# Sparse, pooled and memory attention block with a routed expert feed-forward

A Trainium2 kernel in raw Bass, and a series of changes to it. Each change is traced through the code, then its result is given.

Each engine runs its own program, and semaphores written by hand are what order one engine against another. The sync queue streams weight chunks into the six slots of `raw`, each with a `landed` semaphore, and reloads a slot once the last job that uses the old chunk is computed. The tensor engine runs jobs in PSUM banks: `start` waits for the bank's `free` count, the last matmul raises `full`, and the scalar or vector engine that empties the bank raises `free`. For the experts, the scalar engine writes each chunk's high part to `whi`, GpSimd or the vector engine writes the low part to `wlo`, and the tensor engine multiplies the gathered tokens or their activations with both and scatters the results into banks 0 to 3. Thirty-two experts run in pairs, one pair per loop trip and the last pair after the loop, with more rounds of 64 slots where needed, before the final norm and the store.

## The inputs

The reference program's inputs, by name, type and shape:

~~~text
x: float32 [1, 256, 1024]
mem: float32 [1, 256, 1024]
norm_mix: float32 [1, 1024]
norm_mem: float32 [1, 1024]
w_in: float32 [1, 1024, 4888]
cmp_pos: float32 [1, 2, 32, 64]
cmp_w1: float32 [1, 2, 32, 64, 64]
cmp_w2: float32 [1, 2, 64, 64]
w_pool: float32 [1, 4, 64, 64]
pool_scale: float32 [1, 256]
w_mem_kv: float32 [1, 1024, 512]
w_up_nsa: float32 [1, 512, 1024]
w_up_pool: float32 [1, 256, 1024]
w_up_mem: float32 [1, 256, 1024]
w_out: float32 [1, 1024, 1024]
norm_ffn: float32 [1, 1024]
w_router: float32 [1, 1024, 32]
b_router: float32 [1, 32]
w_gate_up: float32 [1, 32, 1024, 2048]
b_gate_up: float32 [1, 32, 2048]
w_down: float32 [1, 32, 1024, 1024]
b_down: float32 [1, 32, 1024]
norm_final: float32 [1024]
~~~

## The kernel

This version passes the check below. Parts that the changes do not touch are left out, as marked.

~~~python
from contextlib import ExitStack
import numpy as np
import concourse.bass as bass
from concourse import mybir
F32 = mybir.dt.float32
F32R = mybir.dt.float32r
BF16 = mybir.dt.bfloat16
I32 = mybir.dt.int32
U32 = mybir.dt.uint32
ALU = mybir.AluOpType
ACT = mybir.ActivationFunctionType
AX = mybir.AxisListType.X
P = 128
D = 1024
T = 256
KD = D // P
NT = T // P
HD = 64
HEADS = 8
GROUPS = 2
MEM_HEADS = 4
SCALE = HD ** -0.5
CMP_BLOCK, CMP_STRIDE = 32, 16
HALF = CMP_BLOCK // 2
NC = (T - CMP_BLOCK) // CMP_STRIDE + 1
CP = 32
POOL_WINDOWS = (2, 4, 8, 16)
PAD = 16
EPS = 1e-5
NEG = -1e30
TINY = 1e-30
LIMIT, ALPHA = 7.0, 1.702
NE = 32
FF = 1024
TOPK = 4
SLOTS = 64
ROUNDS = T // SLOTS
NCOL = ROUNDS * NE
Q0, KV0, NG0, PO0, QM0, MG0 = 0, 512, 1280, 1304, 1560, 1816
NGATE = 3 * HEADS
CONSTS = {}
# ... lines 42 to 49 left out
NCONST = _lay_out()
NF = CONSTS["b_ident"][0]
def constants():
    c = np.zeros((P, NCONST), np.float32)
    def put(name, a):
        lo, hi = CONSTS[name]
        c[:, lo:hi] = np.asarray(a, np.float32).reshape(P, hi - lo)
# ... lines 57 to 74 left out
    put("slot", np.tile(np.arange(P) % SLOTS, (P, 1)))
    put("iota", np.tile(np.arange(NE), (P, 1)))
# ... lines 77 to 85 left out
UNITS = [("nsa", h, v) for h in range(HEADS) for v in range(2)] + [("mem", h, 0) for h in range(MEM_HEADS)]
NU = len(UNITS)
NMG = 24
def fillers(u):
    return range(NMG * u // NU, NMG * (u + 1) // NU)
CHUNKS = [(w, kh) for w in ("q", "kv1", "kv2", "pq", "memkv") for kh in range(2)]
CHUNKS += [(f"mg{j}", kh) for j in range(6) for kh in range(2)]
CHUNKS += [("upn", 0), ("uppm", 0), ("upn", 1), ("uppm", 1)]
CHUNKS += [("out", i) for i in range(4)]
RAW = 6
EXPERT_CHUNKS = 12
SPLIT = 4
POOL_LO = (2, 6, 10)
def lo_step(i):
    mine = [c for c in range(EXPERT_CHUNKS) if (c in POOL_LO) == (i in POOL_LO)]
    return i in POOL_LO, mine.index(i), len(mine)
RING = (0, 1, RAW, RAW + 1, 2, 3, 4, 5)
assert len(CHUNKS) % RAW == 0 and 2 * EXPERT_CHUNKS % len(RING) == 0 and EXPERT_CHUNKS % SPLIT == 0
def job_order():
    jobs, turn = [], [0]
    def work(*names):
        for n in names:
            jobs.append((n, 2 + turn[0] % 6))
            turn[0] += 1
    work("vec", "xT0", "xT1", "xT2", "xT3", "qA", "qB", "kcv", "ksw", "vsw", "mT0", "mT1", "mT2", "mT3",
# ... lines 111 to 127 left out
def pair_of(u):
    kind, h, _ = UNITS[u]
    return h // 2 + (4 if kind == "mem" else 0)
def first_of_pair(u):
    return UNITS[u][1] % 2 == 0 and UNITS[u][2] == 0
def last_of_pair(u):
    return UNITS[u][1] % 2 == 1 and UNITS[u][2] == (UNITS[u][0] == "nsa")
def spans(kind):
    return [(0, T), (T, 2 * T)] if kind == "mem" else [(0, P), (P, P + T)]
def transposed(kind):
    if kind == "mem":
        return [(t * T + k * P, k * T + t * P) for k in range(2) for t in range(NT)]
    return [(0, 0), (P, P), (2 * P, 2 * P)]
LAST_USE = {"q": "qB", "kv1": "vsw", "kv2": "ng", "pq": "qm", "memkv": "vm"}
# ... lines 142 to 156 left out
JOBS, BANK_USES = job_table()
def build(nc, ins, out):
    with ExitStack() as ctx:
        sb = lambda name, shape, dt=F32: ctx.enter_context(nc.sbuf_tensor(name, shape, dt))
        sem = lambda name: ctx.enter_context(nc.semaphore(name))
        raw = sb("raw", [P, RAW, 4, 512])
        cst = sb("cst", [P, NF])
        cb = sb("cb", [P, NCONST - NF], BF16)
        hpart = sb("hpart", [P, 3, NT, D], BF16)
        cbT = sb("cbT", [NE, T])
        bdn = sb("bdn", [NE, D])
        bparts = sb("bparts", [96, 2 * FF], BF16)
        pos = sb("pos", [P, NT, NCOL])
        wgt = sb("wgt", [P, NT, NCOL])
        rounds = sb("rounds", [1, 1], I32)
        comb = sb("comb", [P, NT, NE])
        rtm = sb("rtm", [P, NT, NE])
        cntb = sb("cntb", [1, 8])
        stat = sb("stat", [P, 16])
        def const(name):
            lo, hi = CONSTS[name]
            return cb[:, lo - NF:hi - NF] if lo >= NF else cst[:, lo:hi]
        with ExitStack() as early:
            se = lambda name, shape, dt=F32: early.enter_context(nc.sbuf_tensor(name, shape, dt))
            sigw = se("sigw", [P, 24 * T])
            cstage = se("cstage", [P, NCONST - NF])
            prow = se("prow", [HALF, 2, P])
            vcol = se("vcol", [P, 96])
            w2 = se("w2", [HD, 2, HD])
            kswap = se("kswap", [P, 2, T])
            wpbd = se("wpbd", [P, 2, P])
# ... lines 188 to 257 left out
        ps = ctx.enter_context(nc.psum_tensor("ps", [P, 8, 512], F32))
# ... lines 259 to 283 left out
        def start(eng, name):
            bank, use = JOBS[name]
            if use:
                eng.wait_ge(free[bank], use)
            return ps[:, bank, :]
        def computed(eng, name):
            bank, use = JOBS[name]
            eng.wait_ge(full[bank], use + 1)
            return ps[:, bank, :]
        def taken(eng, name):
            bank, use = JOBS[name]
            eng.wait_ge(free[bank], use + 1)
        def full_of(name):
            return full[JOBS[name][0]]
        def free_of(name):
            return free[JOBS[name][0]]
        counts, chunk_at, arrived_at = [0] * RAW, {}, {}
# ... lines 301 to 304 left out
        landed_before = counts + [0] * (len(RING) - RAW)
        def arrived(eng, w, i):
            c = chunk_at[(w, i)]
            eng.wait_ge(landed[c % RAW], arrived_at[(w, i)])
            return raw[:, c % RAW]
# ... lines 310 to 329 left out
        def ring_slot(par, i):
            s = RING[(EXPERT_CHUNKS * par + i) % len(RING)]
            return s, raw[:, s] if s < RAW else raw2[:, s - RAW]
# ... lines 333 to 337 left out
        def split(eng, n, i):
            by_pool, at, per_expert = lo_step(i)
            eng.wait_ge(e_lo[by_pool], n * per_expert + (at + 1))
        def y_out(t):
            return raw[:, t, 0:2, :].rearrange("p a b -> p (a b)")
        block = ctx.enter_context(nc.Block())
        @block.sync
        def _(sp):
            sources = {"kv1": (KV0, 512), "kv2": (KV0 + 512, NG0 + NGATE - KV0 - 512), "pq": (PO0, 512)}
            sources.update({f"mg{j}": (MG0 + 512 * j, 512) for j in range(6)})
            for t in range(NT):
                sp.dma_start(x_sb[:, t, :], x_d[:, t, :]).then_inc(s_x[t], 16)
            for c, (w, i) in enumerate(CHUNKS):
                s = c % RAW
                if (w, i) == ("kv1", 0):
                    sp.dma_start(mem_sb[:, :, :], mem_d).then_inc(s_mem, 16)
                if c >= RAW:
                    computed(sp, last_use(*CHUNKS[c - RAW]))
                if w in sources:
                    c0, n = sources[w]
                    sp.dma_start(raw[:, s, :, 0:n], w_in[:, 4 * i:4 * i + 4, c0:c0 + n]).then_inc(landed[s], 16)
                elif w == "q":
                    for k in range(4):
                        for g in range(GROUPS):
                            dst = raw[:, s, k].rearrange("p (h g d) -> p h g d", h=4, g=GROUPS)[:, :, g]
                            c0 = Q0 + 4 * HD * g
                            src = w_in[:, 4 * i + k, c0:c0 + 4 * HD].rearrange("p (h d) -> p h d", h=4)
                            sp.dma_start(dst, src).then_inc(landed[s], 16)
                elif w == "memkv":
                    sp.dma_start(raw[:, s], w_memkv[:, 4 * i:4 * i + 4, :]).then_inc(landed[s], 16)
                elif w == "upn":
                    sp.dma_start(raw[:, s], w_upn[:, :, 512 * i:512 * i + 512]).then_inc(landed[s], 16)
                elif w == "uppm":
                    sp.dma_start(raw[:, s, 0:2], w_upp[:, :, 512 * i:512 * i + 512]).then_inc(landed[s], 16)
                    sp.dma_start(raw[:, s, 2:4], w_upm[:, :, 512 * i:512 * i + 512]).then_inc(landed[s], 16)
                else:
                    k, col = 4 * (i % 2), 512 * (i // 2)
                    sp.dma_start(raw[:, s], w_o[:, k:k + 4, col:col + 512]).then_inc(landed[s], 16)
            def load(n, par, i):
                s, dst = ring_slot(par, i)
                sp.dma_start(dst, expert_chunk(n if isinstance(n, int) else n % NE, i)).then_inc(landed[s], 16)
            def load_expert(n, par):
                for i in range(EXPERT_CHUNKS):
                    if i < len(RING):
                        by_pool, at, per_expert = lo_step(i - len(RING) + EXPERT_CHUNKS)
                        sp.wait_ge(e_lo[by_pool], n * per_expert + (at + 1 - per_expert))
                    else:
                        split(sp, n, i - len(RING))
                    load(n, par, i)
            for i in range(EXPERT_CHUNKS):
# ... lines 388 to 392 left out
                else:
                    sp.wait_ge(s_mrg, 4)
                load(0, 0, i)
            sp.wait_ge(s_rounds, 1)
            more_rounds = sp.value_load(rounds[0:1, 0:1], min_val=0, max_val=ROUNDS - 1)
            with sp.Fori(0, more_rounds * (NE // 2) + (NE // 2 - 1)) as i:
# ... lines 399 to 401 left out
            for t in range(NT):
                sp.wait_ge(s_fin, t + 1)
                sp.dma_start(out_d[:, t, :], y_out(t)).then_inc(s_out, 16)
            sp.wait_ge(s_out, 16 * NT)
        @block.tensor
        def _(pe):
            ident = const("ident")
            b_ident = const("b_ident")
            def project(name, parts):
                o = start(pe, name)
                for j, (w, lhs) in enumerate(parts):
                    for k in range(KD):
                        m = pe.matmul(o[:, j * T:(j + 1) * T], lhs(arrived(pe, w, k // 4), k % 4), xT[:, k, :],
                                      start=(k == 0), stop=(k == KD - 1), skip_group_check=True)
                m.then_inc(full_of(name), 1)
            pe.wait_ge(s_const, 16)
            pe.wait_ge(s_vec, 16 * 4)
            o = start(pe, "vec")
            pe.transpose(o[:, 0:18], vrow[:, :], ident[0:18, 0:18])
            for i in range(2):
                m = pe.transpose(o[:, 32 + HALF * i:32 + HALF * (i + 1)], prow[:, i], ident[0:HALF, 0:HALF])
            m.then_inc(full_of("vec"), 1)
            def transposes(prefix, src, ready, count):
                pe.wait_ge(ready, count)
                for j in range(4):
                    o = start(pe, f"{prefix}{j}")
                    for kk in range(2):
                        for t in range(NT):
                            k = 2 * j + kk
                            m = pe.transpose(o[:, kk * T + t * P:kk * T + t * P + P], src[:, t, k * P:(k + 1) * P], ident)
                    m.then_inc(full_of(f"{prefix}{j}"), 1)
            transposes("xT", xn, s_xn, 2)
            for j in range(4):
                taken(pe, f"xT{j}")
            cols = lambda c: (lambda w, k: w[:, k, c:c + P])
            project("qA", [("q", cols(0)), ("q", cols(P))])
            project("qB", [("q", cols(2 * P)), ("q", cols(3 * P))])
            project("kcv", [("kv1", cols(0)), ("kv1", cols(P))])
            project("ksw", [("kv1", cols(2 * P)), ("kv2", cols(0))])
            o = start(pe, "vsw")
            for t in range(NT):
                for v, (w, c) in enumerate((("kv1", 3 * P), ("kv2", P))):
                    for k in range(KD):
                        m = pe.matmul(o[:, (2 * t + v) * P:(2 * t + v + 1) * P], xT[:, k, t * P:(t + 1) * P],
                                      arrived(pe, w, k // 4)[:, k % 4, c:c + P],
                                      start=(k == 0), stop=(k == KD - 1), skip_group_check=True)
            m.then_inc(full_of("vsw"), 1)
            transposes("mT", mem_sb, s_xn, 4)
            o = start(pe, "ng")
            for t in range(NT):
                for k in range(KD):
                    m = pe.matmul(o[:, t * NGATE:(t + 1) * NGATE], xT[:, k, t * P:(t + 1) * P],
                                  arrived(pe, "kv2", k // 4)[:, k % 4, 2 * P:2 * P + NGATE],
                                  start=(k == 0), stop=(k == KD - 1), skip_group_check=True)
            m.then_inc(full_of("ng"), 1)
            for name, src, job in (("swA", qraw[:, 0:2], "qA"), ("swB", qraw[:, 2:4], "qB"), ("swk", kraw[:, :], "ksw")):
                taken(pe, job)
                o = start(pe, name)
                m = pe.matmul(o[:, :], const("swap"), src.rearrange("p a t -> p (a t)"), start=True, stop=True)
                m.then_inc(full_of(name), 1)
            project("pool", [("pq", cols(0)), ("pq", cols(P))])
            project("qm", [("pq", cols(2 * P)), ("pq", cols(3 * P))])
            o = start(pe, "hid")
            pe.wait_ge(s_cmp, 16 * 5)
            for i in range(2):
                pe.wait_ge(s_blk, 2 * i + 2)
                for l in range(HALF):
                    m = pe.matmul(o[0:HD, GROUPS * NC * i:GROUPS * NC * (i + 1)], w1[:, i, l, :],
                                  blk[:, i, l].rearrange("p g n -> p (g n)"),
                                  start=(l == 0), stop=(l == HALF - 1), skip_group_check=True)
            m.then_inc(full_of("hid"), 1)
            for j in range(4):
                taken(pe, f"mT{j}")
            o = start(pe, "km")
            for j in range(2):
                for k in range(KD):
                    m = pe.matmul(o[:, j * T:(j + 1) * T], arrived(pe, "memkv", k // 4)[:, k % 4, j * P:(j + 1) * P],
                                  memT[:, k, :], start=(k == 0), stop=(k == KD - 1), skip_group_check=True)
            m.then_inc(full_of("km"), 1)
            pe.wait_ge(s_hid, 1)
            o = start(pe, "kcvc")
# ... lines 483 to 485 left out
            for g in range(GROUPS):
                m = pe.matmul(o[:, P + HD * g:P + HD * (g + 1)], hrep[:, g].rearrange("p a n -> p (a n)"), w2[:, 1, :],
                              start=True, stop=True, skip_group_check=True)
            m.then_inc(full_of("kcvc"), 1)
            o = start(pe, "vm")
            for t in range(NT):
                for k in range(KD):
                    m = pe.matmul(o[:, t * T:(t + 1) * T], memT[:, k, t * P:(t + 1) * P],
                                  arrived(pe, "memkv", k // 4)[:, k % 4, T:2 * T],
                                  start=(k == 0), stop=(k == KD - 1), skip_group_check=True)
            m.then_inc(full_of("vm"), 1)
            pe.wait_ge(s_z, 1)
            pe.wait_ge(s_pw, 16 * 4)
            pe.wait_ge(s_zeros, 1)
            o = start(pe, "zp")
            for j in range(2):
                m = pe.matmul(o[:, j * T:(j + 1) * T], wpbd[:, j, :], zt[:, j, :], start=True, stop=True,
                              skip_group_check=True)
            m.then_inc(full_of("zp"), 1)
            taken(pe, "kcvc")
            pe.wait_ge(s_cb, 1)
            for t in range(NT):
                for g in range(GROUPS):
# ... lines 509 to 511 left out
                    for h in range(4):
                        pe.matmul(o[:, 16 * h:16 * h + NC], qraw[rows, h, t * P:(t + 1) * P], kc[rows, 0:NC],
                                  start=True, stop=False, skip_group_check=True)
                        m = pe.matmul(o[:, 16 * h:16 * h + NC], b_ident, const("b_cmp")[:, t * NC:(t + 1) * NC],
                                      start=False, stop=True, skip_group_check=True)
                    m.then_inc(full_of(name), 1)
            def scores(u):
                kind, h, v = UNITS[u]
# ... lines 520 to 684 left out
            def scatter(n, parity, t):
                pe.wait_ge(e_yc, n + 1)
                for b in (2 * t, 2 * t + 1):
                    m = pe.matmul(ps[:, b, :], scat[:, parity, t * P:(t + 1) * P],
                                  y_sb[:, 512 * (b % 2):512 * (b % 2) + 512], start=False, stop=True, skip_group_check=True)
                m.then_inc(e_sc, 1)
            def expert(n, par, last):
                X, Y = ((4, 5), (6, 7)) if par == 0 else ((6, 7), (4, 5))
                banks = (X[0], X[1], Y[0], Y[1])
                def passes(i, stationary, bank, first):
                    k0 = 4 * (i % 2) if i < 8 else 4 * ((i - 8) // 2)
                    split(pe, n, i)
                    for w in (whi, wlo):
                        for k in range(4):
                            m = pe.matmul(ps[:, bank, :], stationary[:, k0 + k, :], w[:, i % SPLIT, k, :],
                                          start=(first and w is whi and k == 0), stop=True, skip_group_check=True)
                    m.then_inc(e_mul, 1)
                for q in range(4):
                    if q == 0:
                        pe.wait_ge(e_trl, 2 * n + 1)
                        pe.wait_ge(e_bs, n + 1)
                        pe.wait_ge(e_gah, n + 1)
                        pe.wait_ge(e_gal, n + 1)
                    if q == 1:
                        pe.wait_ge(e_gur, 4 * n + 1)
                    if q == 2:
                        pe.wait_ge(e_yc, n + 1)
                    col = (0, FF, 512, FF + 512)[q]
                    pe.matmul(ps[:, banks[q], :], bsel[:, par, :], bparts[:, col:col + 512], start=True, stop=False,
                              skip_group_check=True)
                    for i in (2 * q, 2 * q + 1):
                        passes(i, xe[:, par], banks[q], False)
                    if q == 2:
                        turn_act(n, 0, X[0], True)
                        if not last:
                            pe.wait_ge(e_gur, 4 * n + 3)
                            gather(n + 1, X[1])
                scatter(n, 1 - par, 0)
                pe.wait_ge(e_trl, 2 * n + 2)
                pe.wait_ge(e_st, n + 2)
                passes(8, aT, X[0], True)
                if last:
                    pe.wait_ge(e_gur, 4 * n + 3)
                else:
                    pe.wait_ge(e_gah, n + 2)
                    pe.wait_ge(e_gal, n + 2)
                passes(9, aT, X[1], True)
                if last:
                    scatter(n, 1 - par, 1)
                turn_act(n, 1, Y[0], False)
                if not last:
                    scatter(n, 1 - par, 1)
                pe.wait_ge(e_trl, 2 * n + 3)
                passes(10, aT, X[0], False)
                passes(11, aT, X[1], False)
# ... lines 740 to 746 left out
                expert(i * 2 + 1, 1, False)
            taken(pe, "cbT")
            pe.wait_ge(s_bdn, 16)
            for b in range(4):
                pe.matmul(ps[:, b, :], cbT[:, (b // 2) * P:(b // 2 + 1) * P], bdn[:, 512 * (b % 2):512 * (b % 2) + 512],
                          start=False, stop=True, skip_group_check=True)
            expert(more_rounds * NE + (NE - 2), 0, False)
            expert(more_rounds * NE + (NE - 1), 1, True)
            for t in range(NT):
                scatter(more_rounds * NE + NE, 1, t)
        @block.scalar
        def _(act):
            act.dma_start(cst[:, :], ins["consts"][:, 0:NF]).then_inc(s_const, 16)
            act.dma_start(vrow[0:8, :], ins["norm_mix"][0].rearrange("(k p) -> k p", p=P)).then_inc(s_vec, 16)
            act.dma_start(vrow[8:16, :], ins["norm_mem"][0].rearrange("(k p) -> k p", p=P)).then_inc(s_vec, 16)
            act.dma_start(vrow[16:18, :], ins["pool_scale"][0].rearrange("(k p) -> k p", p=P)).then_inc(s_vec, 16)
            act.dma_start(prow[:, :, :], ins["cmp_pos"][0].rearrange("i (l a) d -> l i (a d)", a=2)).then_inc(s_vec, 16)
            def sumsq(src, junk, t, count):
                act.activation(junk, src, ACT.Square, accum_out=stat[:, t:t + 1]).then_inc(s_ss, 1)
                act.wait_ge(s_ss, count)
            def deviation(count, lo, cols=(0, NT)):
                act.wait_ge(s_var, count)
                a = stat[:, lo + 2 + cols[0]:lo + 2 + cols[1]]
                act.activation(a, a, ACT.Sqrt).then_inc(s_sd, 1)
            def take(name, dst, o=None, **kw):
                o = computed(act, name) if o is None else o
                act.activation(dst, o, kw.pop("func", ACT.Copy), **kw).then_inc(free_of(name), 1)
            for t in range(NT):
                act.wait_ge(s_x[t], 16)
                sumsq(x_sb[:, t, :], xn[:, t, :], t, t + 1)
            deviation(1, 0)
            o = computed(act, "vec")
            act.activation(vcol[:, 0:18], o[:, 0:18], ACT.Copy)
            take("vec", vcol[:, 32:32 + CMP_BLOCK], o[:, 32:32 + CMP_BLOCK])
            act.wait_ge(s_mem, 16)
            for t in range(NT):
                sumsq(mem_sb[:, t, :], bufM[:, t * D:(t + 1) * D], 4 + t, t + 3)
            deviation(2, 4)
            take("qA", qraw[:, 0:2].rearrange("p a t -> p (a t)"))
            take("qB", qraw[:, 2:4].rearrange("p a t -> p (a t)"))
            o = computed(act, "kcv")
            act.activation(kcv[:, :].rearrange("p a t -> p (a t)"), o, ACT.Copy)
            act.activation(kswap[HD:P].rearrange("p a t -> p (a t)"), o[0:HD], ACT.Copy)
            take("kcv", kswap[0:HD].rearrange("p a t -> p (a t)"), o[HD:P])
            take("ksw", kraw[:, :].rearrange("p a t -> p (a t)"))
            take("vsw", vnat[:, :].rearrange("p t v d -> p (t v d)"))
            o = computed(act, "ng")
            take("ng", gates[:, :].rearrange("p t n -> p (t n)"), o[:, 0:NT * NGATE], func=ACT.Exp, scale=-1.0)
            o = computed(act, "pool")
            take("pool", pb[0][:, :, PAD:], o[:, :].rearrange("p (a t) -> p a t", a=2))
            take("qm", qm[:, :].rearrange("p a t -> p (a t)"))
            o = computed(act, "hid")
            act.activation(hide[:, :, :].rearrange("p i n -> p (i n)"), o[0:HD, 0:2 * GROUPS * NC], ACT.Exp,
                           scale=-1.0).then_inc(s_hexp, 1)
            take("km", km[:, :].rearrange("p a t -> p (a t)"))
            take("vm", vm[:, :].rearrange("p a t -> p (a t)"))
# ... lines 803 to 806 left out
            pcv = pc[:, :, :, :].rearrange("p t h n -> p (t h) n")[:, :, 0:NC]
            act.activation(pcv, pcv, ACT.Exp, scale=SCALE).then_inc(s_ce, 1)
            def unit_exp(u):
                act.wait_ge(s_nm, u + 1)
                o = ps[:, JOBS[f"S{u}"][0], :]
                for t, (a, b) in enumerate(spans(UNITS[u][0])):
                    m = act.activation(pbuf[:, u % 3, a:b], o[:, a:b], ACT.Exp, bias=us[:, u % 3, 2 + t:3 + t],
                                       scale=SCALE, accum_out=us[:, u % 3, 4 + t:5 + t])
                m.then_inc(free_of(f"S{u}"), 1)
            def take_pair(u):
                pair = pair_of(u)
                o = computed(act, f"o{pair}")
                dst = onsa[:, pair, :] if pair < 4 else omem[:, pair - 4, :]
                take(f"o{pair}", dst, o[:, 0:T])
# ... lines 821 to 835 left out
            def first_hi(i):
                chunk_landed(act, 0, 0, i)
                act.activation(whi[:, i], ring_slot(0, i)[1], ACT.Copy).then_inc(e_hi, 1)
            act.wait_ge(s_mrg, 4)
            for i in range(SPLIT):
                first_hi(i)
            def next_part(part, t):
                if part:
                    act.wait_ge(s_rest, NT * (part - 1) + t + 1)
                src = bufM if part else bufB
                act.activation(hpart[:, part, t, :], src[:, t * D:(t + 1) * D], ACT.Copy).then_inc(s_part, 1)
            for t in range(NT):
                computed(act, f"acc{2 * t}")
                computed(act, f"acc{2 * t + 1}")
                sumsq(ps[:, 2 * t:2 * t + 2, :].rearrange("p b n -> p (b n)"), h2[:, t, :], 8 + t, t + 5)
                deviation(3 + t, 8, (t, t + 1))
                act.wait_ge(s_h2, t + 1)
                next_part(0, t)
            def router_exp(t):
                act.wait_ge(s_rv, t + 1)
                act.activation(ex4[:, t, 0:TOPK], top[:, t, 0:TOPK], ACT.Exp, bias=ex4[:, t, 5:6],
                               accum_out=ex4[:, t, 4:5]).then_inc(s_re, 1)
            next_part(1, 0)
            router_exp(0)
            next_part(1, 1)
            next_part(2, 0)
            router_exp(1)
            next_part(2, 1)
# ... lines 864 to 868 left out
            for signal in (e_yc, e_st):
                act.sem_inc(signal, 1)
            act.dma_start(gfin[:, :], ins["norm_final"].partition_broadcast(P)).then_inc(s_gf, 16)
            def tokens_hi(n, par, bank):
                act.wait_ge(e_ga, n + 1)
                act.activation(xe[:, par, :, 0:SLOTS], ps[:, bank, :].rearrange("p (k s) -> p k s", s=SLOTS),
                               ACT.Copy).then_inc(e_gah, 1)
            def expert(n, par, last):
                X, Y = ((4, 5), (6, 7)) if par == 0 else ((6, 7), (4, 5))
                banks = (X[0], X[1], Y[0], Y[1])
                more = lambda i: i + SPLIT < EXPERT_CHUNKS or not last
                def ahead(i):
                    if more(i):
                        act.wait_ge(e_mul, n * EXPERT_CHUNKS + (i + 1))
                        c = i + SPLIT
                        chunk_landed(act, n, par, c)
                        act.activation(whi[:, c % SPLIT], ring_slot(par, c)[1], ACT.Copy).then_inc(e_hi, 1)
                def low_rows(q):
                    act.wait_ge(e_mul, n * EXPERT_CHUNKS + (2 * q + 2))
                    act.activation((glow, ulow)[q % 2][:, :], ps[SLOTS:P, banks[q], :], ACT.Copy).then_inc(e_low, 1)
                def sigmoid(b):
                    act.wait_ge(e_gm, n * 2 + (b + 1))
                    act.activation(s_sb[:, :], g_sb[:, :], ACT.Sigmoid, scale=ALPHA).then_inc(e_sg, 1)
                def act_hi(b, bank):
                    act.wait_ge(e_tr, n * 2 + (b + 1))
                    act.activation(aT[:, 4 * b:4 * b + 4, 0:SLOTS],
                                   ps[:, bank, 0:4 * SLOTS].rearrange("p (k s) -> p k s", s=SLOTS),
                                   ACT.Copy).then_inc(e_trh, 1)
                ahead(0)
                low_rows(0)
                ahead(1)
                ahead(2)
                sigmoid(0)
                low_rows(1)
                ahead(3)
                ahead(4)
                act.wait_ge(e_tr, n * 2 + 1)
                act.activation(scat[:, par, :], ps[:, X[0], T:2 * T], ACT.Copy).then_inc(e_st, 1)
                act_hi(0, X[0])
                low_rows(2)
                if not last:
                    tokens_hi(n + 1, 1 - par, X[1])
                ahead(5)
                ahead(6)
                sigmoid(1)
                low_rows(3)
                ahead(7)
                ahead(8)
                act_hi(1, Y[0])
                ahead(9)
                ahead(10)
                act.wait_ge(e_mul, n * EXPERT_CHUNKS + EXPERT_CHUNKS)
                act.activation(y_sb[:, :], ps[:, X[0]:X[0] + 2, :].rearrange("p b n -> p (b n)"), ACT.Copy).then_inc(e_yc, 1)
                ahead(11)
            tokens_hi(0, 0, 5)
            act.wait_ge(s_rounds, 1)
            more_rounds = act.value_load(rounds[0:1, 0:1], min_val=0, max_val=ROUNDS - 1)
            with act.Fori(0, more_rounds * (NE // 2) + (NE // 2 - 1)) as i:
                expert(i * 2, 0, False)
                expert(i * 2 + 1, 1, False)
            expert(more_rounds * NE + (NE - 2), 0, False)
            expert(more_rounds * NE + (NE - 1), 1, True)
            act.activation(stat[:, 4:5], stat[:, 0:1], ACT.Sqrt)
            for t in range(NT):
                act.wait_ge(e_sc, more_rounds * (2 * NE) + (2 * NE + 1 + t))
                sumsq(ps[:, 2 * t:2 * t + 2, :].rearrange("p b n -> p (b n)"), y_out(NT + t), 12 + t, t + 7)
                deviation(5 + t, 12, (t, t + 1))
        @block.vector
        def _(dve):
            n_link = [0]
            def link(m):
                n_link[0] += 1
                m.then_inc(s_dve, 1)
                dve.wait_ge(s_dve, n_link[0])
            def variance(lo, squares, count, cols=(0, NT)):
                sums, var = stat[:, lo + cols[0]:lo + cols[1]], stat[:, lo + 2 + cols[0]:lo + 2 + cols[1]]
                dve.wait_ge(s_ss, squares)
                dve.tensor_scalar(var, sums, 1.0 / D, EPS, ALU.mult, ALU.add).then_inc(s_var, 1)
                dve.wait_ge(s_sd, count)
                link(dve.reciprocal(sums, var))
            def sigmoid_of_exp(a):
                link(dve.tensor_scalar(a, a, 1.0, None, ALU.add))
                link(dve.reciprocal(a, a))
            dve.memset(ones1[:, :], 1.0).then_inc(s_zero, 1)
            dve.memset(pc[:, :, :, :], 0.0).then_inc(s_zero, 1)
            link(dve.memset(hrep[:, :, :, :], 0.0))
            variance(0, 2, 1)
            for t in range(NT):
                dve.tensor_scalar(xn[:, t, :], x_sb[:, t, :], stat[:, t:t + 1], None, ALU.mult).then_inc(s_xn, 1)
            taken(dve, "vec")
            def scaled(name, dst, col):
                o = computed(dve, name)
                dve.tensor_tensor(dst, o[:, :].rearrange("p (k t) -> p k t", t=T),
                                  vcol[:, col:col + 2].unsqueeze(2).to_broadcast([P, 2, T]), ALU.mult).then_inc(free_of(name), 1)
            for j in range(4):
                scaled(f"xT{j}", xT[:, 2 * j:2 * j + 2, :], 2 * j)
            variance(4, 4, 2)
            for t in range(NT):
                dve.tensor_scalar(mem_sb[:, t, :], mem_sb[:, t, :], stat[:, 4 + t:5 + t], None, ALU.mult).then_inc(s_xn, 1)
            dve.wait_ge(s_cst2, 16)
            dve.tensor_copy(cb[:, :], cstage[:, :]).then_inc(s_cb, 1)
            for j in range(4):
                scaled(f"mT{j}", memT[:, 2 * j:2 * j + 2, :], 8 + 2 * j)
            taken(dve, "ng")
            sigmoid_of_exp(gates[:, :, :].rearrange("p t n -> p (t n)"))
            dve.wait_ge(s_const, 16)
            for name, job, src, dst in (("swA", "qA", qraw[:, 0:2], qrot[:, 0:2]), ("swB", "qB", qraw[:, 2:4], qrot[:, 2:4]),
                                        ("swk", "ksw", kraw[:, :], krot[:, :])):
# ... lines 977 to 980 left out
                other = rtmp[:, 1, :].rearrange("p (a t) -> p a t", a=2)
                dve.tensor_tensor(other, o[:, :].rearrange("p (a t) -> p a t", a=2), wide("sin"), ALU.mult).then_inc(free_of(name), 1)
                taken(dve, name)
                link(dve.tensor_tensor(own, src, wide("cos"), ALU.mult))
# ... lines 985 to 989 left out
            dve.tensor_tensor(hid[:, :, :].rearrange("p i n -> p (i n)"), o[0:HD, 0:2 * GROUPS * NC],
                              hide[:, :, :].rearrange("p i n -> p (i n)"), ALU.mult).then_inc(free_of("hid"), 1)
            taken(dve, "hid")
            for g in range(GROUPS):
# ... lines 994 to 996 left out
            dve.tensor_copy(kc[:, 0:NC], o[:, 0:NC])
            dve.tensor_copy(vc[:, :], o[:, P:2 * P]).then_inc(free_of("kcvc"), 1)
            for t in range(NT):
                for g in range(GROUPS):
# ... lines 1001 to 1095 left out
            def table_columns(i):
                dve.tensor_scalar(pos[:, :, NE * i:NE * (i + 1)], rtm[:, :, :], -1.0 - SLOTS * i, None, ALU.add)
                link(dve.tensor_copy(wgt[:, :, NE * i:NE * (i + 1)], comb[:, :, :]))
# ... lines 1099 to 1103 left out
            def make_onehot(n):
                for t in range(NT):
                    m = dve.tensor_scalar(onehot[:, t, :], const("slot")[:, 0:SLOTS], col(pos, t, n), None, ALU.is_equal)
                m.then_inc(e_oh, 1)
            def col(table, t, n):
                return table[:, t, n:n + 1] if isinstance(n, int) else table[:, t, bass.ds(n, 1)]
            def tokens_lo(n, par, bank):
                dve.wait_ge(e_gah, n + 1)
                dve.tensor_tensor(xe[:, par, :, SLOTS:P], ps[:, bank, :].rearrange("p (k s) -> p k s", s=SLOTS),
                                  xe[:, par, :, 0:SLOTS].bitcast(F32), ALU.subtract).then_inc(e_gal, 1)
            def expert(n, par, last):
                X, Y = ((4, 5), (6, 7)) if par == 0 else ((6, 7), (4, 5))
                banks = (X[0], X[1], Y[0], Y[1])
                def ahead(i):
                    if i + SPLIT < EXPERT_CHUNKS or not last:
                        split_lo(n, par, i + SPLIT)
                def both_rows(q):
                    dve.wait_ge(e_low, n * 4 + (q + 1))
                    dve.tensor_tensor((g_sb, u_sb)[q % 2][:, :], ps[0:SLOTS, banks[q], :], (glow, ulow)[q % 2][:, :],
                                      ALU.add).then_inc(e_gur, 1)
                    dve.wait_ge(e_gur, n * 4 + (q + 2))
                def gate(b):
                    both_rows(2 * b)
                    dve.tensor_scalar(g_sb[:, :], g_sb[:, :], LIMIT, None, ALU.min).then_inc(e_gm, 1)
                def up(b):
                    both_rows(2 * b + 1)
                    dve.tensor_scalar(u_sb[:, :], u_sb[:, :], LIMIT, -LIMIT, ALU.min, ALU.max).then_inc(e_dv, 1)
                    dve.wait_ge(e_gm, n * 2 + (b + 1))
                    dve.wait_ge(e_dv, n * 4 + (2 * b + 1))
                    dve.scalar_tensor_tensor(u_sb[:, :], u_sb[:, :], 1.0, g_sb[:, :], ALU.add, ALU.mult).then_inc(e_dv, 1)
                    dve.wait_ge(e_dv, n * 4 + (2 * b + 2))
                    dve.wait_ge(e_sg, n * 2 + (b + 1))
                    dve.tensor_tensor(a_sb[:, b, :], u_sb[:, :], s_sb[:, :], ALU.mult).then_inc(e_act, 1)
                def act_lo(b, bank):
                    dve.wait_ge(e_trh, n * 2 + (b + 1))
                    dve.tensor_tensor(aT[:, 4 * b:4 * b + 4, SLOTS:P], ps[:, bank, 0:4 * SLOTS].rearrange("p (k s) -> p k s", s=SLOTS),
                                      aT[:, 4 * b:4 * b + 4, 0:SLOTS].bitcast(F32), ALU.subtract).then_inc(e_trl, 1)
                dve.wait_ge(e_st, n + 1)
                for t in range(NT):
                    m = dve.tensor_scalar(gw[:, t, :], const("slot"), col(pos, t, n), col(wgt, t, n), ALU.is_equal, ALU.mult)
                m.then_inc(e_gw, 1)
                if not last:
                    dve.wait_ge(e_ga, n + 1)
                    make_onehot(n + 1)
                ahead(0)
                gate(0)
                ahead(1)
                ahead(2)
                up(0)
                ahead(3)
                ahead(4)
                dve.wait_ge(e_st, n + 2)
                act_lo(0, X[0])
                gate(1)
                if not last:
                    tokens_lo(n + 1, 1 - par, X[1])
                ahead(5)
                ahead(6)
                up(1)
                ahead(7)
                act_lo(1, Y[0])
                ahead(8)
                ahead(9)
                ahead(10)
                ahead(11)
# ... lines 1169 to 1173 left out
            o = computed(dve, "cnt")
            dve.tensor_reduce(cntb[:, 0:1], o[0:1, 0:NE], AX, ALU.max).then_inc(free_of("cnt"), 1)
            taken(dve, "cnt")
            link(dve.tensor_scalar(cntb[:, 1:2], cntb[:, 0:1], float(SLOTS), None, ALU.is_gt))
# ... lines 1178 to 1189 left out
            dve.wait_ge(s_gf, 16)
            for t in range(NT):
                variance(12, 7 + t, 5 + t, (t, t + 1))
                dve.scalar_tensor_tensor(y_out(t), ps[:, 2 * t:2 * t + 2, :].rearrange("p b n -> p (b n)"), stat[:, 12 + t:13 + t],
                                         gfin[:, :], ALU.mult, ALU.mult).then_inc(s_fin, 1)
        @block.gpsimd
        def _(pool):
            n_link = [0]
            def link(m):
                n_link[0] += 1
                m.then_inc(s_pool, 1)
                pool.wait_ge(s_pool, n_link[0])
            pool.dma_start(cstage[:, :], ins["consts"][:, NF:NCONST]).then_inc(s_cst2, 16)
            link(pool.memset(wpbd[0:HD, :, HD:P], 0.0))
            link(pool.memset(wpbd[HD:P, :, 0:HD], 0.0))
            for b in pb:
                link(pool.memset(b[:, :, 0:PAD], 0.0))
            pool.sem_inc(s_zeros, 1)
            arrived(pool, "q", 1)
            for g in range(GROUPS):
                rows = slice(HD * g, HD * g + HD)
                for i in range(2):
                    src = ins["cmp_w1"][0, i].rearrange("(l a) d e -> a d l e", a=2)[g]
                    pool.dma_start(w1[rows, i], src).then_inc(s_cmp, 16)
                for j in range(2):
                    pool.dma_start(wpbd[rows, j, rows], ins["w_pool"][0, 2 * j + g]).then_inc(s_pw, 16)
            pool.dma_start(w2[:, :, :], ins["cmp_w2"][0].rearrange("i e f -> e i f")).then_inc(s_cmp, 16)
            pool.dma_start(wrt[:, :, :], ins["w_router"][0].rearrange("(k p) e -> p k e", p=P)).then_inc(s_rt, 16)
            pool.dma_start(brt[:, :], ins["b_router"]).then_inc(s_rt, 16)
            taken(pool, "vec")
            taken(pool, "kcv")
            for i in range(2):
# ... lines 1222 to 1236 left out
            def doubled(dst, src, rows, blocks, shift):
                link(pool.tensor_tensor(dst[rows, blocks, PAD:], src[rows, blocks, PAD:],
                                        src[rows, blocks, PAD - shift:PAD + T - shift], ALU.add))
# ... lines 1240 to 1243 left out
            pinv = const("pinv").rearrange("p (j t) -> p j t", j=2)
            pool.wait_ge(s_const, 16)
            for j in range(2):
                for rows, src in ((lo, b), (hi, c)):
# ... lines 1248 to 1251 left out
            for i in range(3):
                pool.dma_start(bsrc[NE * i:NE * (i + 1), :], ins["b_gate_up"][0]).then_inc(s_bias, 16)
            pool.dma_start(gffn, ins["norm_ffn"][0].partition_broadcast(P)).then_inc(s_gffn, 16)
            pool.dma_start(bdn[:, :], ins["b_down"][0]).then_inc(s_bdn, 16)
            pool.wait_ge(s_bias, 48)
            for i in range(3):
# ... lines 1258 to 1262 left out
            def lo_part(n, par, i):
                pool.wait_ge(e_hi, n * EXPERT_CHUNKS + (i + 1))
                pool.tensor_tensor(wlo[:, i % SPLIT], ring_slot(par, i)[1], whi[:, i % SPLIT].bitcast(F32),
                                   ALU.subtract).then_inc(e_lo[True], 1)
# ... lines 1267 to 1285 left out
            def expert(n, par, last):
                for i in POOL_LO[1:]:
                    if not last:
                        pool.wait_ge(e_yc, n + 1)
                    lo_part(n, par, i)
                if not last:
                    bias_row(n + 1, 1 - par)
                    lo_part(n + 1, 1 - par, POOL_LO[0])
# ... lines 1294 to 1298 left out
_INS = ["x", "mem", "norm_mix", "norm_mem", "w_in", "cmp_pos", "cmp_w1", "cmp_w2", "w_pool", "pool_scale", "w_mem_kv",
        "w_up_nsa", "w_up_pool", "w_up_mem", "w_out", "norm_ffn", "w_router", "b_router", "w_gate_up", "b_gate_up",
        "w_down", "b_down", "norm_final"]
def kernel(**inputs):
# ... lines 1303 to 1307 left out
    ins = {n[3:]: nc.dram_tensor(n, a.shape, mybir.dt.from_np(a.dtype), kind="ExternalInput").ap()
           for n, a in arrays.items()}
    out = nc.dram_tensor("out", (1, T, D), F32, kind="ExternalOutput").ap()
# ... lines 1311 to 1314 left out
~~~

## The check

Each version is built for the chip and then run in the instruction-level simulator with its race detector on. The run must end, and the outputs must be finite and agree with the reference within bounds. A version can fail by a data race (a PSUM bank conflict among them), a semaphore race, a deadlock, NaN or inf, wrong values, a read of memory that it has not written, or a refusal by the build. The simulator fills memory that was never written with NaN and refuses most reads of bytes that still belong to an earlier tile.

## Change 1, to the kernel above

~~~diff
--- before.py
+++ after.py
@@ -95,7 +95,7 @@
 RAW = 6
 EXPERT_CHUNKS = 12
 SPLIT = 4
-POOL_LO = (2, 6, 10)
+POOL_LO = (2, 5, 8, 10)
 def lo_step(i):
     mine = [c for c in range(EXPERT_CHUNKS) if (c in POOL_LO) == (i in POOL_LO)]
     return i in POOL_LO, mine.index(i), len(mine)
@@ -172,7 +172,7 @@
         comb = sb("comb", [P, NT, NE])
         rtm = sb("rtm", [P, NT, NE])
         cntb = sb("cntb", [1, 8])
-        stat = sb("stat", [P, 16])
+        stat = sb("stat", [P, 24])
         def const(name):
             lo, hi = CONSTS[name]
             return cb[:, lo - NF:hi - NF] if lo >= NF else cst[:, lo:hi]
@@ -347,6 +347,7 @@
             sources.update({f"mg{j}": (MG0 + 512 * j, 512) for j in range(6)})
             for t in range(NT):
                 sp.dma_start(x_sb[:, t, :], x_d[:, t, :]).then_inc(s_x[t], 16)
+            sp.dma_start(cst[:, :], ins["consts"][:, 0:NF]).then_inc(s_const, 16)
             for c, (w, i) in enumerate(CHUNKS):
                 s = c % RAW
                 if (w, i) == ("kv1", 0):
@@ -756,7 +757,6 @@
                 scatter(more_rounds * NE + NE, 1, t)
         @block.scalar
         def _(act):
-            act.dma_start(cst[:, :], ins["consts"][:, 0:NF]).then_inc(s_const, 16)
             act.dma_start(vrow[0:8, :], ins["norm_mix"][0].rearrange("(k p) -> k p", p=P)).then_inc(s_vec, 16)
             act.dma_start(vrow[8:16, :], ins["norm_mem"][0].rearrange("(k p) -> k p", p=P)).then_inc(s_vec, 16)
             act.dma_start(vrow[16:18, :], ins["pool_scale"][0].rearrange("(k p) -> k p", p=P)).then_inc(s_vec, 16)
@@ -771,6 +771,8 @@
             def take(name, dst, o=None, **kw):
                 o = computed(act, name) if o is None else o
                 act.activation(dst, o, kw.pop("func", ACT.Copy), **kw).then_inc(free_of(name), 1)
+            act.wait_ge(s_zero, 1)
+            act.activation(stat[:, 17:18], stat[:, 16:17], ACT.Sqrt)
             for t in range(NT):
                 act.wait_ge(s_x[t], 16)
                 sumsq(x_sb[:, t, :], xn[:, t, :], t, t + 1)
@@ -928,7 +930,7 @@
                 expert(i * 2 + 1, 1, False)
             expert(more_rounds * NE + (NE - 2), 0, False)
             expert(more_rounds * NE + (NE - 1), 1, True)
-            act.activation(stat[:, 4:5], stat[:, 0:1], ACT.Sqrt)
+            act.activation(stat[:, 18:19], stat[:, 16:17], ACT.Sqrt)
             for t in range(NT):
                 act.wait_ge(e_sc, more_rounds * (2 * NE) + (2 * NE + 1 + t))
                 sumsq(ps[:, 2 * t:2 * t + 2, :].rearrange("p b n -> p (b n)"), y_out(NT + t), 12 + t, t + 7)
@@ -949,6 +951,7 @@
             def sigmoid_of_exp(a):
                 link(dve.tensor_scalar(a, a, 1.0, None, ALU.add))
                 link(dve.reciprocal(a, a))
+            dve.memset(stat[:, 16:17], 0.0).then_inc(s_zero, 1)
             dve.memset(ones1[:, :], 1.0).then_inc(s_zero, 1)
             dve.memset(pc[:, :, :, :], 0.0).then_inc(s_zero, 1)
             link(dve.memset(hrep[:, :, :, :], 0.0))
@@ -1199,13 +1202,13 @@
                 n_link[0] += 1
                 m.then_inc(s_pool, 1)
                 pool.wait_ge(s_pool, n_link[0])
-            pool.dma_start(cstage[:, :], ins["consts"][:, NF:NCONST]).then_inc(s_cst2, 16)
             link(pool.memset(wpbd[0:HD, :, HD:P], 0.0))
             link(pool.memset(wpbd[HD:P, :, 0:HD], 0.0))
             for b in pb:
                 link(pool.memset(b[:, :, 0:PAD], 0.0))
             pool.sem_inc(s_zeros, 1)
             arrived(pool, "q", 1)
+            pool.dma_start(cstage[:, :], ins["consts"][:, NF:NCONST]).then_inc(s_cst2, 16)
             for g in range(GROUPS):
                 rows = slice(HD * g, HD * g + HD)
                 for i in range(2):
~~~

The change gives four expert chunks to the GpSimd low-part split, moves the `cst` load to the sync queue, delays the `cstage` load, and adds an early Sqrt activation and points both it and the late one at a zeroed `stat` column. Two things are to be checked: whether every wait on `s_zero` still covers the memset it needs, and whether the `e_lo` counts from `lo_step` match the increments made for each chunk.

The vector engine now issues the `stat[:, 16:17]` memset first, then those of `ones1` and `pc`, raising `s_zero` to 1, 2 and 3. Its queue is a strict FIFO, so `act.wait_ge(s_zero, 1)` passes on the memset that the early Sqrt reads. Later users need no exact count: `deviation(1, 0)` holds the scalar engine for an `s_var` increment that stands behind `link(dve.memset(hrep[:, :, :, :], 0.0))`, and `transposes("xT", xn, s_xn, 2)` holds the tensor engine for increments further on. All four memsets precede the Exp on `pcv` and the late Sqrt.

`lo_step` ranks chunks 2, 5, 8, 10 for GpSimd, so `split` waits for 4n+1 to 4n+4. GpSimd makes chunk 2 one expert ahead and then `POOL_LO[1:]` in order, which gives those counts. The vector engine's `ahead` hands over chunks in ascending order, the order in which `mine` ranks the other eight. In `load_expert`, chunk 1 replaces chunk 5 and waits for 4n-2, which is 4(n-1)+2.

`s_const` and `s_cst2` each still come from one load of 16. The sync queue's `cst` load has no wait in front of it, and the q chunks that `cstage` now follows are loaded unconditionally.

Verdict: it passes the check.

Result: the version passed the check.

## Change 2, to the kernel above

~~~diff
--- before.py
+++ after.py
@@ -347,6 +347,7 @@
             sources.update({f"mg{j}": (MG0 + 512 * j, 512) for j in range(6)})
             for t in range(NT):
                 sp.dma_start(x_sb[:, t, :], x_d[:, t, :]).then_inc(s_x[t], 16)
+            sp.dma_start(cst[:, :], ins["consts"][:, 0:NF]).then_inc(s_const, 16)
             for c, (w, i) in enumerate(CHUNKS):
                 s = c % RAW
                 if (w, i) == ("kv1", 0):
~~~

The change adds a load of the constants into `cst` on the sync queue and leaves the scalar queue's existing load of the same buffer in place. Two things are to be checked: whether a wait for 16 on `s_const` still means that `cst` has fully landed, and whether the two DMA writes to `cst` are ordered against each other and against its readers.

The scalar queue's load and the added sync load both write `cst[:, :]`, and both carry `.then_inc(s_const, 16)`, so the total is 32. Each is a 128-partition copy split over 16 DMA engines, and each engine adds 1 per copy when its own data has landed. `pe.wait_ge(s_const, 16)` and the same waits on the vector engine and GpSimd can pass on eight engines counted twice, while the other eight have delivered nothing. A count of 16 no longer means that `cst` has landed.

The scalar queue issues its load as its first instruction. The sync queue issues the other after two `x_sb` loads, with no `wait_ge` before it. The Trainium skill, page "DMA: Bandwidth & Descriptors", states that only a waited completion semaphore orders one copy after another.

The sync queue's write of `cst` therefore overlaps the scalar queue's write of the same bytes, unordered: a race of write against write. It is met first, since readers are still held for 16 counts. On a chip both writes carry equal bytes; the ambiguous count would do the harm.

Verdict: it fails with a data race.

Result: the version failed with a data race.

~~~text
RaceCondition: Single-core race (core 0)
WRITE(cst) without proper synchronization with prior op WRITE(cst) that updates in_const to 16, but this WRITE only waited on in_const >= 0. Both are SDMA packets (numbered per (queue, engine) ring, over the whole run, in the order their producers registered them): prior is packets on HWDGE queue of Activation (qActDynamicHW) engines 0,1,2,3,4,5,6,7,8,9,10,11,12,13,14,15 (#0 on engine 0); current is packets on HWDGE queue of SP (qSPDynamicHW) engines 0,1,2,3,4,5,6,7,8,9,10,11,12,13,14,15 (#2 on engine 0): different DMA queues, and nothing but a waited semaphore orders packets across queues. Re [cut]
[cut]
~~~

## Change 3, on top of change 1

~~~diff
--- before.py
+++ after.py
@@ -435,8 +435,16 @@
             for j in range(4):
                 taken(pe, f"xT{j}")
             cols = lambda c: (lambda w, k: w[:, k, c:c + P])
-            project("qA", [("q", cols(0)), ("q", cols(P))])
-            project("qB", [("q", cols(2 * P)), ("q", cols(3 * P))])
+            jobs = {"qA": start(pe, "qA"), "qB": start(pe, "qB")}
+            for j in range(2):
+                for kh in range(2):
+                    w = arrived(pe, "q", kh)
+                    for n, (name, o) in enumerate(jobs.items()):
+                        for k in range(4 * kh, 4 * kh + 4):
+                            m = pe.matmul(o[:, j * T:(j + 1) * T], cols((2 * n + j) * P)(w, k % 4), xT[:, k, :],
+                                          start=(k == 0), stop=(k == KD - 1), skip_group_check=True)
+                        if j and kh:
+                            m.then_inc(full_of(name), 1)
             project("kcv", [("kv1", cols(0)), ("kv1", cols(P))])
             project("ksw", [("kv1", cols(2 * P)), ("kv2", cols(0))])
             o = start(pe, "vsw")
~~~

The change replaces the two `project` calls for `qA` and `qB` with one loop nest that alternates between both jobs, column half by column half and chunk by chunk. Two things are to be checked: whether each accumulation group finishes before another `start=True` clears its bank, and whether each job's `full` semaphore is incremented once, on its last matmul.

`job_order` gives banks 2 to 7 in turn, so `vec` has bank 2, `qA` bank 7 and `qB` bank 2 for its second use. `start(pe, "qB")` now comes before the `qA` matmuls; it needs the release of `vec`, which the vector engine already awaited before the `xT` releases that the tensor engine has taken.

With `j` outermost, each job's columns 0:256 receive k = 0 to 3 and then k = 4 to 7 before `j` becomes 1. The `start=True` at j = 1, k = 0 clears the written-bits of that whole bank but not its data, and the left half's eight products are already summed. The other job's `start` touches another bank. Every group is complete before the next clear of its bank.

`if j and kh:` stands inside the loop over jobs and is true only at j = 1, kh = 1. There `m` is that job's k = 7 matmul, the last of its sixteen, so `full` rises once for `qA` and once for `qB`. Matmuls complete in program order, so `qB`'s increment also covers every read of the two q chunks that the sync queue reloads behind it.

Verdict: it passes the check.

Result: the version passed the check.

## Change 4, on top of change 1

~~~diff
--- before.py
+++ after.py
@@ -435,8 +435,16 @@
             for j in range(4):
                 taken(pe, f"xT{j}")
             cols = lambda c: (lambda w, k: w[:, k, c:c + P])
-            project("qA", [("q", cols(0)), ("q", cols(P))])
-            project("qB", [("q", cols(2 * P)), ("q", cols(3 * P))])
+            jobs = {"qA": start(pe, "qA"), "qB": start(pe, "qB")}
+            for kh in range(2):
+                w = arrived(pe, "q", kh)
+                for n, (name, o) in enumerate(jobs.items()):
+                    for j in range(2):
+                        for k in range(4 * kh, 4 * kh + 4):
+                            m = pe.matmul(o[:, j * T:(j + 1) * T], cols((2 * n + j) * P)(w, k % 4), xT[:, k, :],
+                                          start=(k == 0), stop=(k == KD - 1), skip_group_check=True)
+                    if kh:
+                        m.then_inc(full_of(name), 1)
             project("kcv", [("kv1", cols(0)), ("kv1", cols(P))])
             project("ksw", [("kv1", cols(2 * P)), ("kv2", cols(0))])
             o = start(pe, "vsw")
~~~

The change replaces the two `project` calls for `qA` and `qB` with one loop nest that takes chunk half `kh` outermost and both column halves `j` inside it. Two things are to be checked: whether each job's `full` semaphore is incremented once, after its last matmul, and whether the `has_written` bits of each column half survive from its `start` matmul to its last.

`if kh:` stands inside the loop over jobs and after the loop over `j`. At kh = 1 the last `m` of `qA` is j = 1, k = 7, and the same holds for `qB`. Each `full` semaphore rises once, on the matmul that ends the job, so the waits and the reload of the q chunks stay ordered.

Each job owns one bank, with `j` choosing columns 0:256 or 256:512. At kh = 0, j = 0 adds k = 0 to 3 and sets the left half's bits. Then j = 1 issues k = 0 with `start=True`. The Trainium skill, page "PSUM — Partial Sum Buffer", states that such a matmul clears the `has_written` bits of the whole 2 KiB bank, whichever columns it writes.

At kh = 1, j = 0, k = 4 comes with `start=False` onto cleared bits, so it overwrites the left half instead of adding. The sums of k = 0 to 3 are lost there, and only k = 4 to 7 remain. `qraw[:, 0]` and `qraw[:, 2]` then hold queries built from half of the 1024 inputs, and the attention output is wrong.

Verdict: it gives wrong values.

Result: the version gave wrong values.

~~~text
output 0 (1, 256, 1024): relative error 2.014e-02 (under 2e-2 is asked for); farthest at (0, 244, 291): 1.172107219696045 for -3.7891082763671875
~~~

## Change 5, on top of change 3

~~~diff
--- before.py
+++ after.py
@@ -779,8 +779,6 @@
             def take(name, dst, o=None, **kw):
                 o = computed(act, name) if o is None else o
                 act.activation(dst, o, kw.pop("func", ACT.Copy), **kw).then_inc(free_of(name), 1)
-            act.wait_ge(s_zero, 1)
-            act.activation(stat[:, 17:18], stat[:, 16:17], ACT.Sqrt)
             for t in range(NT):
                 act.wait_ge(s_x[t], 16)
                 sumsq(x_sb[:, t, :], xn[:, t, :], t, t + 1)
~~~

The change removes the scalar engine's early wait on `s_zero` and the Sqrt activation from `stat[:, 16:17]` into `stat[:, 17:18]`. Two things are to be checked: whether the late Sqrt that reads `stat[:, 16:17]` is still ordered after the vector engine's memset of it, and whether the `s_zero` and the `s_sd` counts are unaffected by the removal.

The vector engine's first instruction is still `dve.memset(stat[:, 16:17], 0.0).then_inc(s_zero, 1)`. Behind it come two more memsets and `link(dve.memset(hrep[:, :, :, :], 0.0))`, and only then `variance(0, 2, 1)`, whose `tensor_scalar` raises `s_var` to 1. The scalar engine waits for that count in `deviation(1, 0)`, long before the expert loop. The vector queue is a strict FIFO, so the memset is complete when `act.activation(stat[:, 18:19], stat[:, 16:17], ACT.Sqrt)` reads the column after the last expert.

The removed activation had no `then_inc`, and the removed wait only held the scalar engine. `s_zero` still receives its three increments in the same order, so each count stands for the same memset. `s_sd` rises once per `deviation`: 1 and 2 for the two input norms, 3 and 4 from `deviation(3 + t, 8, (t, t + 1))`, 5 and 6 at the end. `variance(0, 2, 1)`, `variance(4, 4, 2)` and `variance(12, 7 + t, 5 + t, (t, t + 1))` meet their counts. `sumsq`, `variance` and `deviation` use columns 0 to 15, so the missing write of column 17 feeds none of them.

Verdict: it passes the check.

Result: the version passed the check.

## Change 6, on top of change 3

~~~diff
--- before.py
+++ after.py
@@ -938,7 +938,7 @@
                 expert(i * 2 + 1, 1, False)
             expert(more_rounds * NE + (NE - 2), 0, False)
             expert(more_rounds * NE + (NE - 1), 1, True)
-            act.activation(stat[:, 18:19], stat[:, 16:17], ACT.Sqrt)
+            act.activation(stat[:, 4:5], stat[:, 0:1], ACT.Sqrt)
             for t in range(NT):
                 act.wait_ge(e_sc, more_rounds * (2 * NE) + (2 * NE + 1 + t))
                 sumsq(ps[:, 2 * t:2 * t + 2, :].rearrange("p b n -> p (b n)"), y_out(NT + t), 12 + t, t + 7)
~~~

The change makes the Sqrt activation after the last expert read `stat[:, 0:1]` and write `stat[:, 4:5]` instead of using columns 16 and 18. Two things are to be checked: whether the vector engine's last write of `stat[:, 0:1]` is ordered before this read, and whether every access of `stat[:, 4:5]` by another engine is ordered before this write.

`variance(0, 2, 1)` writes `stat[:, 0:2]` with `link(dve.reciprocal(sums, var))`, and `link` holds the vector engine until that write is complete. `variance(4, 4, 2)` comes later in the same program and raises `s_var` to 2, a count that the scalar engine waits for in `deviation(2, 4)`. The new read of `stat[:, 0:1]`, after the last expert, is therefore behind the reciprocal. The column holds one over a root of a positive variance, so its Sqrt is finite.

`stat[:, 4:5]` belongs to the memory norm. The vector engine writes it with the reciprocal of `variance(4, 4, 2)` and reads it as the scalar of the `mem_sb` multiply, and the two multiplies raise `s_xn` to 3 and 4. The tensor engine waits for 4 in `transposes("mT", mem_sb, s_xn, 4)` before its `ng` matmuls. The scalar engine waits for `full_of("ng")` through `computed(act, "ng")`, so both multiplies have finished long before the new write.

The scalar engine's own earlier sum in column 4 was closed by `act.wait_ge(s_ss, count)`. The last `variance` calls use columns 12 to 15, so the written value disturbs nothing.

Verdict: it passes the check.

Result: the version passed the check.

## Change 7, to the kernel above

~~~diff
--- before.py
+++ after.py
@@ -778,10 +778,16 @@
             o = computed(act, "vec")
             act.activation(vcol[:, 0:18], o[:, 0:18], ACT.Copy)
             take("vec", vcol[:, 32:32 + CMP_BLOCK], o[:, 32:32 + CMP_BLOCK])
+            taken(act, "vec")
+            for j in (1, 3):
+                o = computed(act, f"xT{j}")
+                for k in (2 * j, 2 * j + 1):
+                    m = act.activation(xT[:, k, :], o[:, (k % 2) * T:(k % 2 + 1) * T], ACT.Copy, scale=vcol[:, k:k + 1])
+                m.then_inc(free_of(f"xT{j}"), 1)
             act.wait_ge(s_mem, 16)
             for t in range(NT):
                 sumsq(mem_sb[:, t, :], bufM[:, t * D:(t + 1) * D], 4 + t, t + 3)
-            deviation(2, 4)
+            deviation(3, 4)
             take("qA", qraw[:, 0:2].rearrange("p a t -> p (a t)"))
             take("qB", qraw[:, 2:4].rearrange("p a t -> p (a t)"))
             o = computed(act, "kcv")
@@ -848,7 +854,7 @@
                 computed(act, f"acc{2 * t}")
                 computed(act, f"acc{2 * t + 1}")
                 sumsq(ps[:, 2 * t:2 * t + 2, :].rearrange("p b n -> p (b n)"), h2[:, t, :], 8 + t, t + 5)
-                deviation(3 + t, 8, (t, t + 1))
+                deviation(4 + t, 8, (t, t + 1))
                 act.wait_ge(s_h2, t + 1)
                 next_part(0, t)
             def router_exp(t):
~~~

The change adds scalar-engine activations that scale `xT1` and `xT3` into `xT`, and raises the counts passed to three later `deviation` calls. Two things are to be checked: whether the `xT1` and `xT3` slices of `xT` have one writer and one `free` increment per bank use, and whether `s_var` can reach each count that `deviation` now waits for.

The vector engine's `for j in range(4):` still calls `scaled` for every `xT` job, so `xT1` and `xT3` are read, scaled and released there. The new loop on the scalar engine reads the same two jobs, writes the same slices `xT[:, 2]`, `xT[:, 3]`, `xT[:, 6]`, `xT[:, 7]`, and raises `free` again. Each slice has two writers and each bank use two increments, so `taken(pe, "xT1")` can pass after one.

`job_order` puts `xT1` in bank 4. Both engines wait for `vec` to be taken and for `full[4]` to reach 1, and neither waits for the other. The scalar and vector engines therefore read bank 4 over all partitions with nothing between them. The Trainium skill, page "PSUM — Partial Sum Buffer", counts two reads of one bank and quadrant as a collision, so this is where the version breaks.

A second fault lies behind it. `variance(4, 4, 2)` raises `s_var` to 2 and waits for `s_sd` 2, while `deviation(3, 4)` waits for `s_var` 3 before giving it: a closed circle. Both engines use bank 4 before reaching those lines.

Verdict: it fails with a data race.

Result: the version failed with a data race.

~~~text
PsumBankConflict: PSUM bank conflict (core 0): Activation READ(ps) and the earlier DVE READ(ps) both use PSUM bank 4, partitions 0-31, and nothing orders them: the earlier instruction is DVE instruction #9 and engine Activation is only synchronized with DVE instructions through #7. Two engines may not access one 2048-byte PSUM bank within the same 32-partition quadrant at the same time, reads included and whether or not their bytes overlap (here partitions 0-127 on DVE and 0-127 on Activation): the bank is one single-ported RAM per partition and the hardware does not arbitrate. On trn2 the NEFF runs to completion and NRT reports TRAINIUM_NC_ERROR_TYPE_PSUM_COLLISION (NRT_EXEC_COMPLETED_WITH_ERR, code 1004), a colliding read can return corrupted data and a colliding Activation or DVE write is mostly dropped; measured for every pairing of a PE write, an Activation read or write and a DVE read or write in one block, clean across quadrants and across banks. Order the two with a semaphore wait, or put them on different banks. (neuron-cc's scheduler fences such pairs, in a pass concourse does not run; Tile serializes the accesses to each PSUM bank.)
[cut]
~~~

## Change 8, on top of change 3

~~~diff
--- before.py
+++ after.py
@@ -443,8 +443,8 @@
                         for k in range(4 * kh, 4 * kh + 4):
                             m = pe.matmul(o[:, j * T:(j + 1) * T], cols((2 * n + j) * P)(w, k % 4), xT[:, k, :],
                                           start=(k == 0), stop=(k == KD - 1), skip_group_check=True)
-                        if j and kh:
-                            m.then_inc(full_of(name), 1)
+                    if kh:
+                        m.then_inc(full_of(name), 1)
             project("kcv", [("kv1", cols(0)), ("kv1", cols(P))])
             project("ksw", [("kv1", cols(2 * P)), ("kv2", cols(0))])
             o = start(pe, "vsw")
~~~

The change moves the `full` increment of the interleaved `qA` and `qB` matmuls out of the loop over jobs and makes it depend on `kh` alone. Two things are to be checked: whether `full_of("qA")` and `full_of("qB")` each receive exactly one increment, and whether each increment sits on the matmul that completes that job's bank.

`if kh:` now has the indentation of `for n, (name, o)`, so it runs after the loop over jobs, when `name` is `"qB"` and `m` is a `qB` matmul. It is true at j = 0 and at j = 1. `full_of("qB")` receives two increments and `full_of("qA")` none.

`qB` is the second use of bank 2, after `vec`, so `computed` waits for `full[2]` to reach 2. The `vec` job gave 1, and the increment at j = 0, kh = 1 gives 2, although columns 256:512 of both jobs are not yet started. `LAST_USE` maps `"q"` to `"qB"`: the sync queue's chunk 6, `("pq", 0)`, waits on that count before it overwrites slot 0 of `raw`. The tensor engine goes on to j = 1, kh = 0 and reads q chunk 0 from that slot through `cols(P)`. The load writes `raw` while the matmul reads it: a data race.

The starved `qA` is a second fault. The scalar engine would wait for `full[7]` in `take("qA", ...)`, and `start(pe, "mT1")` for `free[7]`. The reload comes first, released halfway through the nest.

Verdict: it fails with a data race.

Result: the version failed with a data race.

~~~text
RaceCondition: Single-core race (core 0)
WRITE(raw) without proper synchronization with prior op READ(raw) which is PE instruction #36, but this WRITE is only synchronized with PE instructions through #35. The current op is SDMA packets on HWDGE queue of SP (qSPDynamicHW) engines 0,1,2,3,4,5,6,7,8,9,10,11,12,13,14,15 (#24 on engine 0).
Prior Instruction I-478 :  PE Matmult wait:S[raw_landed0]>=128 out=[dt.float32@ps_set+3840:[[4096, 128], [1, 256]]] in=[dt.float32@bufB_set:[[2048, 128], [1, 256]], dt.float32@raw_set+128:[[12288, 128], [1, 128]]] start_tensor_calc=True stop_tensor_calc=False tile_size=(128, 128) tile_position=(0, 0) 
[cut]
~~~
